# A change to a kernel

A Trainium2 kernel in raw Bass. Each change is traced through the code before it is run; then its result is given, and at the end why.

## The inputs

From the reference program:

~~~python
D_MODEL = 1024
BATCH = 1
SEQ = 256
DEPTH = 2
CHUNK = 64
EPS = 1e-6
ROPE_BASE = 10000.0
RET_HEADS = 4
RET_DIM = 128
RET_VDIM = 128
ATT_HEADS = 8
ATT_DIM = 64
ATT_LEFT_CHUNKS = 8
REL_CLIP = 128
REL_SIZE = CHUNK - 1 + REL_CLIP + 1
SB_HEADS = 16
SB_DIM = 64
SB_BLOCK = 128
N_EXPERTS = 16
N_GROUPS = 4
TOP_K = 2
D_EXPERT = 512
N_EVEN = (DEPTH + 1) // 2
N_ODD = DEPTH // 2
RET_W = RET_HEADS * RET_DIM
RET_VW = RET_HEADS * RET_VDIM
ATT_W = ATT_HEADS * ATT_DIM
EVEN_IN = 2 * RET_W + 2 * RET_VW + 3 * ATT_W
EVEN_MIX = RET_VW + ATT_W
EVEN_SPLITS = (RET_W, 2 * RET_W, 2 * RET_W + RET_VW, 2 * RET_W + 2 * RET_VW,
               2 * RET_W + 2 * RET_VW + ATT_W, 2 * RET_W + 2 * RET_VW + 2 * ATT_W)
SB_W = SB_HEADS * SB_DIM
ODD_IN = 3 * SB_W
HEAD_DIM = 64
ROPE_DIM = HEAD_DIM // 4
ROPE_THETA = 500000.0
Q_BLOCK = 128
FOX_HEADS = D_MODEL // (2 * HEAD_DIM)
NSA_HEADS = D_MODEL // (2 * HEAD_DIM)
NSA_KV_GROUPS = 2
NSA_HPG = NSA_HEADS // NSA_KV_GROUPS
def setup_inputs(seed=0):
    out = dict(first_inputs(seed))
    for name, value in second_inputs(seed + 1).items():
        if name != "x":
            out[name + "_2"] = value
    return out
def setup_inputs(seed=0):
    import zlib
    import numpy as np
    out = dict(_drawn_inputs(seed))
    spreads = {}
    factors = {'att_q_norm_g': 8.0,
     'att_k_norm_g': 3.837,
     'ev_cmp_pos_k_2': 29.431,
     'ev_cmp_pos_v_2': 4.089,
     'od_lambda_2': 8.0,
     'od_subln_g_2': 64.0,
     'att_rel_bias': 3.241}
    for name, (base, spread) in spreads.items():
        noise = np.random.default_rng([zlib.crc32(name.encode()), seed]).standard_normal(out[name].shape)
        drawn = base * np.exp(spread * noise) if base else spread * noise
        out[name] = __import__('jax').numpy.asarray(drawn.astype(out[name].dtype))
    for name, factor in factors.items():
        out[name] = (out[name] * factor).astype(out[name].dtype)
    return out
~~~

## The kernel

This version passes the check below. Parts that the changes do not touch are left out, as marked.

~~~python
import concourse.bass as bass
from concourse import mybir
from contextlib import ExitStack
import numpy as np
F32 = mybir.dt.float32
F32R = mybir.dt.float32r
I32 = mybir.dt.int32
ALU = mybir.AluOpType
ACT = mybir.ActivationFunctionType
AX = mybir.AxisListType
S, D = 256, 1024
TB = S // 128
KD = D // 128
CHUNK = 64
RET_HEADS, RET_DIM = 4, 128
ATT_HEADS = 8
HD = 64
EXPERTS, GROUPS, PER_GROUP, D_EXP = 16, 4, 4, 512
D_FF = 2816
EVEN_IN, ODD_IN, EV_IN, OD_IN = 3584, 3072, 2848, 3072
# ... lines 21 to 23 left out
RING = 3
TILE = 2048
SPLITS = 3
# ... lines 27 to 29 left out
FFN_STEPS = D_FF // FFN_STEP
PASSES = GROUPS
# ... lines 32 to 34 left out
MEM_ORDER = [("k", 0), ("v", 0), ("v", 1), ("k", 1)]
EVEN_ORDER = [0, 1, 4, 5, 2, 6, 3]
PASS_TILES = 6 * PER_GROUP
EV_ORDER = [3, 4, 5, 0, 1, 2]
class Count:
    def __init__(self, sem, at=0):
        self.sem, self.at, self.n = sem, at, 0
    def up(self):
        self.n += 1
        return self.sem, 1
    def now(self):
        return self.sem, self.at + self.n
class Plan:
    def __init__(self):
        self.tiles, self.chunks, self.turns, self.splits = [], [], {}, []
# ... lines 50 to 54 left out
    def tile(self, user="pe", split=True):
# ... lines 56 to 59 left out
            t["order"] = self.pe_tiles
# ... lines 61 to 73 left out
            ready = ("weights_used", self.tiles[tile]["order"] + 1)
# ... lines 75 to 78 left out
        self.chunks.append(dict(q=len(self.chunks), tile=tile, ready=ready, evac=evac, done=self.evac[evac]))
        return len(self.chunks) - 1
    def turn(self, name, items):
        self.turns[name] = (self.n_turns, items)
        self.n_turns += items
def make_plan():
    p = Plan()
    st = {"ada": [], "mem": []}
# ... lines 87 to 97 left out
    def ada(count):
        for _ in range(count):
            j = len(st["ada"])
            st["ada"].append(p.tiles_of(2, user="sum" if j in SUMMED else "ada"))
# ... lines 102 to 104 left out
    def mem():
        st["mem"].append(p.tile(user="mem"))
# ... lines 107 to 117 left out
    for l in range(2):
        p.turn(f"mem{l}", KD)
    p.turn("a0h1", KD)
    for j in range(7):
        group("even_in", "act")
        ada(ADA_EVEN.count(j))
    ada(ADA_A0)
    for j in range(2):
# ... lines 126 to 132 stand in the diff
        group("odd_in", "act", then=mem if j == 1 else lambda: None)
        ada(1 <= j <= ADA_ODD)
# ... lines 135 to 141 stand in the diff
            st["cmp"] = p.tiles_of(2, split=False)
        group("ev_in", "act", min(512, EV_IN - 512 * j))
    p.turn("b0sparse", 8)
    p.turn("b0forget", 8)
    proj("ev_out", D, "dve")
    mem()
# ... lines 148 to 159 left out
def build(nc, a, out):
    plan, st = make_plan()
    tiles, chunks, turns = plan.tiles, plan.chunks, plan.turns
    ctx = ExitStack()
    with ctx:
# ... lines 165 to 176 left out
        X = sb("x_state", [128, TB, D])
        NB = sb("normed", [128, TB, D])
        PR = sb("projected", [128, TB * EVEN_IN])
        QK = sb("qk_features", [128, 16, S])
        AUX = sb("aux", [128, 3072])
# ... lines 182 to 186 left out
        CS = sb("constants", [128, a["consts"].shape[1]])
        GM = sb("feature_gains", [128, 12, KD])
        MOD = sb("modulation", [128, 2, 48])
        SCL = sb("gain_times_scale", [128, 4, KD])
# ... lines 191 to 195 left out
        RW = sb("router_w", [128, KD, EXPERTS])
        RB = sb("router_b", [128, EXPERTS])
        SCR = sb("scratch", [128, 8, 384])
        ST = sb("small", [128, 320])
        VAR = sb("variance", [128, 32])
        ROOT = sb("root", [128, 32])
        RSD = sb("reciprocal_root", [128, 32])
        SS = sb("square_sums", [128, 8])
        PART = sb("partial_variance", [128, 4])
        EPS_ = sb("epsilon", [128, 1])
# ... lines 206 to 219 left out
        ident, ones = CS[:, 0:128], CS[:, 256:384]
        before = CS[:, 128:256]
        strict = CS[:, 128:512]
        upto = CS[:, 512:640]
        after = CS[:, 640:768]
# ... lines 225 to 236 left out
        bias = AUX[:, :].rearrange("p (h n) -> p h n", h=ATT_HEADS)
        HT = QK[:, 0:8, :]
# ... lines 239 to 246 left out
        PS = ctx.enter_context(nc.psum_tensor("banks", [128, 8, 512], F32))
        B = [PS[:, i, :] for i in range(8)]
# ... lines 249 to 254 left out
        high_ready, split_ready = sem("weights_high_ready"), sem("weights_split")
        features_high, features_split = sem("features_high_ready"), sem("features_split")
        feature_turned, ffn_rows = sem("feature_transposed"), sem("ffn_rows_ready")
        weights_used = sem("weights_used")
        chunk_ready = sem("chunk_ready")
        by_name = {"weights_used": weights_used, "chunk_ready": chunk_ready}
        copied = {"act": sem("chunk_taken_by_act"), "dve": sem("chunk_taken_by_dve")}
        ada_used, ada_copied, ada_summed = sem("ada_weights_used"), sem("ada_strips_copied"), sem("ada_summed")
        mem_used, mem_taken = sem("mem_weights_used"), sem("mem_keys_values_taken")
        mod_ready = sem("mod_in_psum")
        mod_taken = sem("mod_taken")
        c_loaded = sem("c_and_a_chunk_loaded")
        turned = sem("transposed")
        turn_taken = [sem("transposed_taken_by_act"), sem("transposed_taken_by_dve")]
# ... lines 269 to 273 left out
        squares = sem("squares_summed")
        var_ready, root_ready, normed = sem("variance_ready"), sem("root_ready"), sem("normed")
        x_ready, consts_made = sem("x_ready"), sem("constants_made")
# ... lines 277 to 296 left out
        scales_ready, gains_loaded, b1_mixed = sem("scales_ready"), sem("gains_loaded"), sem("b1_mixed")
        ask_act, told_act = sem("asked_of_act"), sem("done_by_act")
        plan_ready = sem("routing_ready")
        router_ready = sem("router_products")
# ... lines 301 to 305 left out
        NAMES = ["silu", "hidden", "turned", "turned_high", "turned_split", "y_high", "y_taken", "scattered", "multiplied", "added",
                 "used"]
        moe = {n: sem("moe_" + n) for n in NAMES[:-1]}
# ... lines 309 to 323 left out
        rows_high, rows_by_vector = sem("token_rows_high"), sem("token_rows_by_vector")
        PRR, SCRR, AUXR, NBR = [rounded(name, n) for name, n in (("projected", 5632), ("scratch", 3072), ("aux", 3072),
                                                                 ("normed", TB * D))]
        YH = PRR[:, 0:4096]
        YL = [SCRR[:, 0:2048], AUXR[:, 0:2048]]
        NH = [SCRR[:, 2048:3072], AUXR[:, 2048:3072]]
        NL = [NBR[:, tb * D:(tb + 1) * D] for tb in range(TB)]
        CHOSEN = PRR[:, 4096:4352].rearrange("p (t n) -> p t n", t=TB)
        SEL = CHOSEN.bitcast(F32)
# ... lines 333 to 338 stand in the diff
        FUS = [PR[:, 1536 + 256 * i:1792 + 256 * i] for i in range(2)]
        HHL = PARTS[:, 0:4096].rearrange("p (i k n) -> p k i n", i=2, k=KD)
        FHH, FHL = PARTS[:, 4096:4608], PARTS[:, 4608:5120]
        def slot(n):
            return W[:, n % RING, :]
# ... lines 344 to 352 left out
            s = tiles[n]["split"]
            return [ap.rearrange("p (k n) -> p k n", k=k) for ap in (high(s), low(s))]
        HIGH_AHEAD, LOW_AHEAD = {"a0": (4, 5), "b0": ()}, {"a0": (4, 6), "b0": ()}
        PASS_ORDER = [("g", 0), ("u", 0), ("g", 1), ("u", 1), ("d", 0), ("g", 2), ("u", 2), ("d", 1),
# ... lines 357 to 382 left out
        class Pairs:
# ... lines 384 to 398 left out
            def item(self, i, P):
                name = self.name
                kind, p, b = name[:2], i, 0
# ... lines 402 to 476 left out
        def _(eng):
# ... lines 478 to 490 left out
            def load(n, src):
                for i in range(2):
                    free(n, i)
                    load_half(n, i, src)
# ... lines 495 to 498 left out
            def ada(count=1):
# ... lines 500 to 509 left out
                eng.wait_ge(weights_used, tiles[plan.splits[s]]["order"] + 1)
# ... lines 511 to 513 left out
            def mem():
                kind, l = MEM_ORDER[loaded_mems[0]]
                load(st["mem"][loaded_mems[0]], a[{"k": "ca_wk_2", "v": "ca_wv_2"}[kind]][l])
                loaded_mems[0] += 1
            def stream(name, w):
                for j, (ts, _) in enumerate(st[name]):
                    group(ts, w[j])
            mats = {"g": "exp_w_gate", "u": "exp_w_up", "d": "exp_w_down"}
            def expert_source(l, kind, group, e, half):
                w = a[mats[kind]][l].rearrange("(g e) i x p n -> g e i x p n", e=PER_GROUP)
                return w[group, e, half]
# ... lines 525 to 542 stand in the diff
                eng.wait_ge(plan_ready, 2 * l + 1)
                over = eng.value_load(FLAG[0:1, 0:1], min_val=0, max_val=1)
                group = eng.value_load(FLAG[0:1, 1:2], min_val=0, max_val=GROUPS - 1)
                with eng.If(over == 1):
                    eng.wait_ge(split_ready, 2 * (tiles[base + PASSES * PASS_TILES + SPLITS - 1]["split"] + 1))
                    for i, (kind, e) in enumerate(PASS_ORDER):
                        for half in range(2):
                            n = 2 * i + half
                            if n >= RING:
                                eng.wait_ge(ovf[l]["used"], n - RING + 1)
# ... lines 553 to 556 left out
            def feed_forward(l):
                base = st[f"ffn{l}"]
# ... lines 559 to 563 left out
                first_split = tiles[base]["split"]
                if tiles[base - 1]["user"] == "mem":
                    eng.wait_ge(mem_used, tiles[base - 1]["order"] + 1)
                with eng.Fori(0, (FFN_STEPS - 1) // 2) as it:
                    for j in range(6):
                        n = base + 2 + j
                        src = source(j % 3, it * 2 + 1 + j // 3)
# ... lines 571 to 627 left out
        def _(eng):
# ... lines 629 to 636 left out
                eng.wait_ge(split_ready, 2 * (tiles[n]["split"] + 1))
# ... lines 638 to 652 left out
            def stay_busy(bank, count):
                for _ in range(count):
                    eng.matmul(B[bank][:, :], FILL[:, :], FILL[:, :].unsqueeze(1).to_broadcast([128, 4, 128]),
                               start=True, stop=True, skip_group_check=True)
            def turn(name, source, busy=()):
                first, items = turns[name]
                for i in range(items):
                    x = first + i
                    if i >= 4 and busy:
                        stay_busy(4, busy[i - 4])
                    if x >= 4:
                        eng.wait_ge(turn_taken[x % 2], (x - 4) // 2 + 1)
                    for tb in range(TB):
                        mm = eng.transpose(B[x % 4][:, tb * 128:(tb + 1) * 128], source(i, tb), ident)
                    mm.then_inc(*trn.up())
            def turns_taken(name):
                first, items = turns[name]
                for e in range(2):
                    eng.wait_ge(turn_taken[e], (first + items) // 2)
# ... lines 672 to 719 left out
                              (high(tiles[t]["split"])[:, 0:4 * n], low(tiles[t]["split"])[:, 0:4 * n])]
# ... lines 721 to 730 left out
            def project(name, width=lambda j: 512, between=lambda j: None, fresh=None, halfway=lambda j: None):
                for j, (ts, qs) in enumerate(st[name]):
                    group(ts, qs, width(j), None if j else fresh, lambda: halfway(j))
                    between(j)
            def ada_part(j, i, bank):
                if j in IN_SPLITS:
                    n = IN_SPLITS.index(j)
                    if i == 0:
                        eng.wait_ge(chunk_loaded[n], 16 + 32)
                    w = (IN_HIGH, IN_LOW)[i][:, (len(st["even_in"]) * 2 - 3 + n) % SPLITS, :]
                else:
                    t = st["ada"][j][i]
                    loaded(t)
                    w = slot(t)
                w = w.rearrange("p (k n) -> p k n", k=4)
                for k in range(4):
                    mm = eng.matmul(B[bank][32 * k:32 * (k + 1), :], CF[:, 4 * i + k:4 * i + k + 1].to_broadcast([128, 32]),
                                    w[:, k, :], start=i == 0, stop=i == 1, skip_group_check=True)
                mm.then_inc(ada_used, 1)
            def ada_parts(j, bank):
                for i in range(2):
                    ada_part(j, i, bank)
            def modulate(j, bank, after=0, at=0):
                acc, bank = ACC[j % 2], B[bank]
                if j in SUMMED:
                    column = ones[:, 0:1]
                    eng.wait_ge(ada_summed, 2 * (tiles[st["ada"][j][1]]["order"] + 1))
                else:
                    column = one_in_32
                    eng.wait_ge(ada_copied, STRIPS.index(j) + 1)
                if after:
                    eng.wait_ge(mod_taken, after)
                if (j % 12) // 2 in (2, 5):
                    mm = eng.matmul(bank[:, :], column.to_broadcast([128, 128]), acc, start=True, stop=True)
                else:
                    for i in range(4):
                        mm = eng.matmul(bank[:, at + i:at + i + 1], acc[:, i * 128:(i + 1) * 128], column,
                                        start=True, stop=True)
                mm.then_inc(mod_ready, 1)
# ... lines 770 to 785 left out
            def turn_normed(name, busy=()):
                normed_n[0] += 1
                eng.wait_ge(normed, normed_n[0])
                turn(name, lambda i, tb: NB[:, tb, i * 128:(i + 1) * 128], busy)
# ... lines 790 to 978 left out
            def scatter(m, taken, sources):
                for c in range(4):
                    h, tb = c // 2, c % 2
                    backs = [BACK[:, back * S + tb * 128:back * S + (tb + 1) * 128] for back, _ in sources]
                    for i, (_, y) in enumerate(sources):
                        eng.matmul(B[4 + c][:, :], backs[i], YH[:, y * D + h * 512:y * D + (h + 1) * 512],
                                   start=i == 0, stop=False)
                    if c == 0:
                        eng.wait_ge(m["y_taken"], taken)
                    for i, (_, y) in enumerate(sources):
# ... lines 989 to 1001 stand in the diff
                eng.matmul(B[7][:, 4:8], ones, hot[:, 0, :], start=True, stop=False)
                eng.matmul(B[7][:, 4:8], before, hot[:, 1, :], start=False, stop=True)
                eng.matmul(B[7][:, 8:12], ones, hot[:, 0, :], start=True, stop=False)
                eng.matmul(B[7][:, 8:12], ones, hot[:, 1, :], start=False, stop=True).then_inc(router_ready, 1)
# ... lines 1006 to 1013 stand in the diff
                combine_weights()
                stay_busy(0, 6)
                eng.wait_ge(mod_taken, 16 + 8 * l)
                first_split = tiles[base]["split"]
                with eng.Fori(0, PASSES) as p:
                    def wait_tile(i):
                        eng.wait_ge(split_ready, p * 2 * PASS_TILES + 2 * (first_split + i + 1))
                        return high(first_split + i), low(first_split + i)
                    experts_pass(moe, p + PASSES * l, p + 5 * l, wait_tile, False)
# ... lines 1023 to 1118 left out
                            mm.then_inc(feature_turned, 2)
                    features_wait(RET_HEADS)
# ... lines 1121 to 1134 stand in the diff
            turn_normed("a1h1", (2, 2, 2, 2))
            def in_odd(j):
                if 2 <= j:
                    modulate(14 + j, 2 + j % 2, 13 + j)
# ... lines 1139 to 1142 left out
            eng.wait_ge(mod_taken, 20)
            P1 = pview(ODD_IN)
            eng.wait_ge(copied["act"], chunks[st["odd_in"][-1][1][-1]]["done"])
# ... lines 1146 to 1148 left out
            def stick_scores(t):
# ... lines 1150 to 1152 left out
                for to, keys, asks in ((slice(0, 256), slice(0, 128), slice(0, 256)),
                                       (slice(256, 384), slice(128, 256), slice(128, 256))):
                    for e in range(2):
                        rows = slice(HD * e, HD * (e + 1))
# ... lines 1157 to 1160 left out
            for t in range(STICKS + 2):
# ... lines 1162 to 1173 left out
                if t >= 2:
# ... lines 1175 to 1180 left out
                    for e in range(2):
                        h, rows = 2 * (t - 2) + e, slice(HD * e, HD * (e + 1))
                        v = [P1[:, jb, 2048 + HD * h:2048 + HD * (h + 1)] for jb in range(TB)]
                        eng.matmul(B[6][rows, 0:256], v[0], A[:, e, 0:256], start=True, stop=False)
                        mm = eng.matmul(B[6][rows, 128:256], v[1], A[:, e, 256:384], start=False, stop=True)
                    mm.then_inc(stick_valued, 1)
                if t in (2, 4, 6, 8):
                    modulate(19 + t // 2, 7, 19 + t // 2)
# ... lines 1189 to 1198 stand in the diff
            HC = ST[:, 0:60]
            def sparse_source(i, tb):
# ... lines 1201 to 1297 left out
                s0, f0 = tiles[base]["split"], FFN_STEPS * l
# ... lines 1299 to 1364 left out
        def _(eng):
# ... lines 1366 to 1375 left out
            def splits(end):
                while at_split[0] < end:
                    s = at_split[0]
                    at_split[0] += 1
                    t = tiles[plan.splits[s]]
                    for i in range(2):
                        eng.wait_ge(w_loaded[t["slot"]][i], t["loaded"])
                        if s >= SPLITS and i == 0:
                            eng.wait_ge(weights_used, tiles[plan.splits[s - SPLITS]]["order"] + 1)
                        eng.activation(half_of(high(s), i, t["size"]), half_of(slot(t["n"]), i, t["size"]), ACT.Copy)\
                           .then_inc(high_ready, 1)
# ... lines 1387 to 1391 left out
            def take_turned(name, dst, affine=None, split=False):
                first, items = turns[name]
                for i in range(items):
                    x = first + i
                    if x % 2 == 0:
                        eng.wait_ge(turned, x + 1)
                        if affine is None or affine(i) is None:
                            ins = eng.activation(dst(i), B[x % 4][:, 0:S], ACT.Copy)
                        else:
                            g, s = affine(i)
                            if s is None:
                                ins = eng.activation(dst(i), B[x % 4][:, 0:S], ACT.Copy, scale=g)
                            else:
                                ins = eng.activation(dst(i), B[x % 4][:, 0:S], ACT.Identity, scale=g, bias=s)
                        ins.then_inc(turn_taken[0], 1)
                    if split and i % 2 == 1:
                        high_features(i - 1, 2, (x + 1) // 2)
# ... lines 1409 to 1423 left out
                    last = min(end, tiles[ts[1]]["split"] + 3)
# ... lines 1425 to 1428 left out
            sq, warmed = [0], [0]
            def warm(function):
                warmed[0] += 1
                eng.activation(WARM[:, warmed[0] - 1:warmed[0]], EPS_[:, :], function)
            def square(dst, src, at):
                sq[0] += 1
                eng.activation(dst, src, ACT.Square, accum_out=SS[:, at:at + 1]).then_inc(squares, 1)
# ... lines 1436 to 1442 left out
            def norm_x(n):
                warm(ACT.Sqrt)
                for tb in range(TB):
                    if n:
                        eng.wait_ge(x_ready, 2 * n - 1 + tb)
                    elif tb == 0:
                        eng.wait_ge(x_loaded, 16)
                    square(NB[:, tb, :], X[:, tb, :], tb)
                    if n:
                        eng.wait_ge(squares, sq[0])
                        eng.activation(ROOT[:, tb:tb + 1], SS[:, tb:tb + 1], ACT.Sqrt, scale=1.0 / D, bias=EPS_[:, :])\
                           .then_inc(root_ready, 1)
# ... lines 1455 to 1460 stand in the diff
                eng.wait_ge(squares, sq[0])
                eng.activation(ROOT[:, to:to + 1], SS[:, sums:sums + 1], ACT.Sqrt, scale=1.0 / D,
                               bias=PART[:, part:part + 1]).then_inc(root_ready, 1)
            def norm_rows(places):
                seen = set()
                for i, (bank, h, tb, ready) in enumerate(places):
# ... lines 1467 to 1487 left out
            def norm_project(name, done):
                qs = [(q, j, tb) for j, (_, pair_) in enumerate(st[name]) for tb, q in enumerate(pair_)]
                warm(ACT.Sqrt)
                for j, (ts, _) in enumerate(st[name]):
                    splits(tiles[ts[1]]["split"] + 3)
                norm_rows(chunk_places(qs))
                norm_new_x(done)
            def await_ask():
                asked[0] += 1
                eng.wait_ge(ask_act, asked[0])
# ... lines 1498 to 1568 left out
            def experts_pass(m, P, G, l, y, used_at, high_at, exact):
# ... lines 1570 to 1615 left out
                eng.wait_ge(m["used"], used_at(2 * PLACE["d", 3] + 1))
                for h in range(2):
# ... lines 1618 to 1636 stand in the diff
                        for x in range(2):
                            eng.wait_ge(w_loaded[t["slot"]][x], t["loaded"] + p * (16 * PASS_TILES // RING))
                            if x == 0:
                                eng.wait_ge(weights_used, p * PASS_TILES + (t["order"] - SPLITS + 1))
                            eng.activation(half_of(high(t["split"]), x), half_of(slot(t["n"]), x), ACT.Copy)\
# ... lines 1642 to 1648 left out
            def feature(i):
                return HT[:, i, :]
            def copy_ada(j, bank):
                eng.wait_ge(ada_used, 2 * (STRIPS.index(j) + 1))
                eng.activation(ACC[j % 2], B[bank][:, :], ACT.Copy).then_inc(ada_copied, 1)
            def take_mem(m, halves):
                kind, l = MEM_ORDER[m]
# ... lines 1656 to 1679 left out
            end = tiles[st["even_in"][-1][0][1]]["split"] + 1
# ... lines 1681 to 1686 left out
                last = min(end, tiles[ts[1]]["split"] + 3)
# ... lines 1688 to 1711 left out
            def in_a0(t):
# ... lines 1713 to 1718 left out
                if t <= 3:
                    copy_ada(10 + t, 6)
                if t == 3:
                    eng.wait_ge(ada_used, 2 * (STRIPS.index(IN_SPLITS[-1]) + 1))
            copy_ada(9, 6)
            attention(Pairs("a0", P0), HIGH_AHEAD["a0"], in_a0)
# ... lines 1725 to 1737 stand in the diff
            take_project("odd_in", lambda j, tb: P1[:, tb, j * 512:(j + 1) * 512],
                         tiles[st["odd_in"][-1][0][1]]["split"] + 1)
            take_turned("a1qk", lambda i: QK[:, i, :], lambda i: (HD ** -0.5, None) if i < 8 else None)
            eng.preload_act_table_set("natural_log_exp_and_others")
            for t in range(STICKS + 3):
                if t < STICKS:
                    eng.wait_ge(stick_scored, t + 1)
                    g = stick_logs_at(t)
                    eng.activation(g, stick_banks(t), ACT.Abs).then_inc(*done.up())
                    eng.wait_ge(*done.now())
                    eng.activation(g, g, ACT.Exp, scale=-1.0).then_inc(*done.up())
                    eng.wait_ge(*done.now())
                    eng.activation(g, g, ACT.Ln, bias=1.0).then_inc(stick_log, 1)
# ... lines 1751 to 1755 left out
                if 2 <= t < STICKS + 2:
                    eng.wait_ge(stick_valued, t - 1)
                    eng.activation(HH[:, t - 2, :], B[6][:, 0:S], ACT.Copy).then_inc(stick_high, 1)
# ... lines 1759 to 1767 stand in the diff
            P2 = pview(EV_IN)
            first_split = tiles[st["ev_in"][0][0][0]]["split"]
            for j, (ts, qs) in enumerate(st["ev_in"]):
                lo = 512 * EV_ORDER[j]
                splits(first_split + (4, 6, 8, 10, 11, 12)[j])
                if j == 4:
                    eng.wait_ge(gates_summed, 1)
                    eng.activation(CT, B[2][:, 0:S], ACT.Copy).then_inc(gates_copied, 1)
                if j == 5:
                    eng.wait_ge(cmp_dve, 4)
                    eng.activation(ST[:, 60:120], ST[:, 60:120], ACT.Tanh, scale=0.7978845608028654).then_inc(cmp_act, 1)
# ... lines 1779 to 1797 left out
            for e in range(2):
                rows = slice(HD * e, HD * (e + 1))
# ... lines 1800 to 1810 left out
                s = tiles[st[f"caq{l}"][0]]["split"]
# ... lines 1812 to 1820 left out
            def feed_forward(l):
# ... lines 1822 to 1824 left out
                splits(tiles[st[f"caq{l}"][0]]["split"] + 5)
                base, f0 = tiles[st[f"ffn{l}"]], FFN_STEPS * l
# ... lines 1827 to 1859 left out
                end = tiles[st[f"ffn{l}"] + 3 * FFN_STEPS - 1]["order"] + 1
# ... lines 1861 to 1885 left out
        def _(eng):
            vec = Count(vec_done)
            V = eng.tensor_tensor
            told, roots, sqn = [0], [0], [0]
            def settle():
                eng.wait_ge(*vec.now())
# ... lines 1892 to 1894 left out
            def wide(ap, *shape):
                return ap.to_broadcast(list(shape))
# ... lines 1897 to 1900 left out
            def splits(end):
                while at_split[0] < end:
                    s = at_split[0]
                    at_split[0] += 1
                    n = plan.splits[s]
                    for i in range(2):
                        eng.wait_ge(high_ready, 2 * s + i + 1)
                        low_half(s, n, i, tiles[n]["size"])
# ... lines 1909 to 1912 left out
            def take_turned(name, dst, affine=None, split=False):
# ... lines 1914 to 1937 left out
            def normalise(src):
# ... lines 1939 to 1942 left out
                ins.then_inc(normed, 1)
            def norm_x():
                sqn[0] += TB
                for tb in range(TB):
                    roots[0] += 1
                    eng.wait_ge(root_ready, roots[0])
                    eng.reciprocal(RSD[:, tb:tb + 1], ROOT[:, tb:tb + 1]).then_inc(*vec.up())
# ... lines 1950 to 1963 stand in the diff
                        tmp = PR[:, (q % 4) * 512:(q % 4 + 1) * 512]
                        V(tmp, B[4 + q % 4][:, :], GB[:, gate, j * 512:(j + 1) * 512], ALU.mult).then_inc(copied["dve"], 1)
# ... lines 1966 to 1971 stand in the diff
            taken = copied["dve"]
            def low_parts(count, gain=None, first=0):
# ... lines 1974 to 1990 left out
            def add_normed(gain, places, done, new=True):
                seen = set()
                for i, (bank, h, tb) in enumerate(places):
# ... lines 1994 to 1997 left out
                    to = slice(h * 512, (h + 1) * 512)
                    V(NB[:, tb, to], B[bank][:, :], GB[:, gain, to], ALU.mult).then_inc(taken, 1)
                    if tb in seen:
# ... lines 2001 to 2005 left out
                        for x in range(2):
                            to = slice(x * 512, (x + 1) * 512)
# ... lines 2008 to 2026 left out
                splits(tiles[st[name][1][0][1]]["split"] + 3)
# ... lines 2028 to 2119 left out
            def copy_ada(j, bank):
                eng.wait_ge(ada_used, 2 * (STRIPS.index(j) + 1))
                eng.tensor_copy(ACC[j % 2], B[bank][:, :]).then_inc(ada_copied, 1)
# ... lines 2123 to 2128 left out
                    acc, t = ACC[j % 2], tiles[st["ada"][j][k // 4]]
# ... lines 2130 to 2144 left out
            def ada_take(j, bank, at=0):
                l, i = j // 12, j % 12
                if i == 4:
                    eng.wait_ge(gates_loaded, 16 * (l + 1))
                eng.wait_ge(mod_ready, j + 1)
                bank, to = B[bank], MOD[:, l, 4 * i:4 * i + 4]
                ada_taken[0] += 1
                if i // 2 in (2, 5):
                    g = GB[:, int(i // 2 == 5), (i % 2) * 512:(i % 2 + 1) * 512]
                    V(g, bank[:, :], g, ALU.add).then_inc(mod_taken, 1)
                else:
                    V(to, bank[:, at:at + 4], ABF[:, l, 4 * i:4 * i + 4], ALU.add).then_inc(mod_taken, 1)
                if i in (3, 9):
                    n = 2 * l + i // 6
                    eng.wait_ge(mod_taken, ada_taken[0])
                    at = 8 + 24 * (i // 6)
                    eng.scalar_tensor_tensor(out=SCL[:, n, :], in0=MOD[:, l, at:at + 8], scalar=1.0, in1=GM[:, n, :],
                                             op0=ALU.add, op1=ALU.mult).then_inc(scales_ready, 1)
            def route(l):
# ... lines 2164 to 2193 left out
                V(hot, mark, wide(gid.unsqueeze(2), 128, TB, GROUPS), ALU.is_equal).then_inc(groups_chosen, 1)
                base, rest = ST[:, 232:234], ST[:, 234:236]
                eng.tensor_scalar(base, gid, 8.0, float(SLOTS), ALU.add, ALU.mult).then_inc(*vec.up())
                settle()
                eng.tensor_scalar(rest, base, -1.0, float(SLOTS * (GROUPS - 1)), ALU.mult, ALU.add).then_inc(*vec.up())
                G = [SCR[:, tb, 0:64].rearrange("p (g j i) -> p g j i", g=4, j=4) for tb in range(TB)]
                E = [SCR[:, 2 + tb, 0:64].rearrange("p (g j i) -> p g j i", g=4, j=4) for tb in range(TB)]
                other = [wide(v4(sel)[:, tb].unsqueeze(2), 128, 4, 4, 4) for tb in range(TB)]
# ... lines 2202 to 2209 stand in the diff
                eng.tensor_reduce(pos, rk, AX.X, ALU.add).then_inc(*vec.up())
                settle()
                late, slot_in = ST[:, 230:232], ST[:, 236:238]
                eng.scalar_tensor_tensor(out=late, in0=pos, scalar=float(SLOTS), in1=rest, op0=ALU.is_ge, op1=ALU.mult)\
                   .then_inc(*vec.up())
                V(slot_in, pos, base, ALU.add).then_inc(*vec.up())
# ... lines 2216 to 2325 left out
            def add_scattered(m, l, n0):
                for c in range(4):
# ... lines 2328 to 2332 left out
                    eng.wait_ge(m["multiplied"], n)
                    xs = X[:, tb, h * 512:(h + 1) * 512]
# ... lines 2335 to 2352 stand in the diff
                        t = tiles[first["n"] + i]
                        for x in range(2):
                            eng.wait_ge(high_ready, p * 2 * PASS_TILES + (2 * t["split"] + x + 1))
                            low_half(t["split"], t["n"], x)
                    experts_pass(moe, p + PASSES * l, p + 5 * l, p,
                                 lambda i: p * PASS_TILES + (first["order"] + i + 1), low_at, False)
# ... lines 2359 to 2365 left out
            def feature(i):
# ... lines 2367 to 2389 left out
            def in_even(j):
# ... lines 2391 to 2404 left out
                if j == 3:
                    eng.wait_ge(a0_squared, 4)
                    for x in range(2):
                        for tb in range(TB):
                            to = 16 * tb + 8 * x
# ... lines 2410 to 2428 left out
            def in_a0(t):
# ... lines 2430 to 2439 left out
                if t == 1:
                    for i in range(2):
                        parts[0] += 2
                        eng.wait_ge(features_high, parts[0])
                        hl, hh = [ap[:, 2 * i:2 * i + 2, :].rearrange("p k n -> p (k n)") for ap in (HL, HH)]
                        V(hl, B[2 + i][:, :], hh.bitcast(F32), ALU.subtract).then_inc(features_split, 2)
# ... lines 2446 to 2455 stand in the diff
            def in_odd(j):
                if j >= 2:
                    ada_take(14 + j, 2 + j % 2)
            eng.tensor_scalar(minus_upto, before, 1.0, None, ALU.subtract).then_inc(*vec.up())
            eng.tensor_scalar(minus_ones, ones, -1.0, None, ALU.mult).then_inc(*vec.up())
            eng.tensor_copy(stick_ident, ident).then_inc(*vec.up())
            eng.tensor_scalar(stick_mask, strict, 1.0, 2.0 ** 100, ALU.subtract, ALU.mult).then_inc(*vec.up())
# ... lines 2463 to 2467 left out
            for t in range(STICKS + 3):
# ... lines 2469 to 2474 left out
                if 2 <= t < STICKS + 2:
                    eng.wait_ge(stick_high, t - 1)
                    V(HL[:, t - 2, :], B[6][:, 0:S], HH[:, t - 2, :].bitcast(F32), ALU.subtract).then_inc(stick_split, 1)
                if t < STICKS:
                    ada_steps(2)
                if t in (2, 4, 6, 8):
# ... lines 2481 to 2489 stand in the diff
            P2 = pview(EV_IN)
            ANG, N_, CSB = SCR[:, 0, 0:32], SCR[:, 0, 32:64], SCR[:, 4, 0:32]
# ... lines 2492 to 2646 left out
                s = tiles[st[f"caq{l}"][0]]["split"]
# ... lines 2648 to 2654 left out
                splits(tiles[st[f"caq{l}"][0]]["split"] + 5)
# ... lines 2656 to 2823 left out
    lead, (rows, columns) = w.shape[:-2], w.shape[-2:]
    blocks, steps = columns // width, rows // (256 * tiles)
    w = w.reshape(lead + (tiles, 2, steps, 128, blocks, width))
    at = len(lead)
    order = tuple(range(at)) + tuple(at + i for i in (4, 0, 1, 3, 2, 5))
# ... lines 2829 to 2851 left out
    rows = [g("norm1_g")[0], g("norm2_g")[0], g("norm1_g")[1], g("norm2_g")[1]]
# ... lines 2853 to 2863 left out
    at = np.clip(np.arange(S)[:, None] - np.arange(S)[None, :], -(CHUNK - 1), 128) + CHUNK - 1
# ... lines 2865 to 2881 left out
~~~

## The check

Each version is built for the chip and then run in the instruction-level simulator with its race detector on. The run must end, and the outputs must be finite and agree with the reference within bounds. A version can fail by a data race, a semaphore race, a deadlock, NaN or inf, wrong values, a read of memory that it has not written, or a refusal by the build. The simulator fills memory that was never written with NaN and refuses most reads of bytes that still belong to an earlier tile.

## Change 1, to the kernel above

~~~diff
--- before.py
+++ after.py
@@ -126,7 +126,7 @@
         ada(j)
         group("even_out", "dve")
     ada(ADA_OUT - 1)
-    p.turn("a0h2", KD)
+    p.turn("a0raw", 4)
     experts(0)
     p.turn("a1h1", KD)
     for j in range(6):
@@ -135,7 +135,7 @@
     p.turn("a1qk", 16)
     ada(ADA_A1)
     proj("odd_out", D, "dve")
-    p.turn("a1h2", KD)
+    p.turn("a1raw", 4)
     experts(1)
     for j in EV_ORDER:
         if j == EV_ORDER[-1]:
@@ -333,6 +333,8 @@
         SLOT_ROWS = PR[:, 5640:6664]
         BACK = PRR[:, 4352:5632]
         WSL = PR[:, 5632:5636]
+        RWG = PR[:, 6664:6792].rearrange("p (k n) -> p k n", k=KD)
+        ROUTER_SHIFT = PR[:, 6792:6808]
         FSG = [PR[:, 256 * i:256 * (i + 1)] for i in range(2)]
         FHE = PR[:, 512:1024]
         FGS = [PR[:, 1024 + 256 * i:1280 + 256 * i] for i in range(2)]
@@ -525,18 +527,17 @@
             def experts(l):
                 base = st[f"moe{l}"]
                 first_split = tiles[base]["split"]
-                for n in range(base - RING, base):
-                    if "split" in tiles[n]:
-                        eng.wait_ge(split_ready, 2 * tiles[n]["split"] + 2)
-                    else:
-                        eng.wait_ge({"ada": ada_used, "mem": mem_used}[tiles[n]["user"]], tiles[n]["order"] + 1)
-                with eng.Fori(0, PASSES) as g:
+                for i, (kind, e) in enumerate(PASS_ORDER):
+                    for half in range(2):
+                        load(base + 2 * i + half, expert_source(l, kind, 0, e, half))
+                with eng.Fori(0, PASSES - 1) as g:
                     for i, (kind, e) in enumerate(PASS_ORDER):
                         for half in range(2):
                             n = base + 2 * i + half
-                            src = expert_source(l, kind, g, e, half)
+                            src = expert_source(l, kind, g + 1, e, half)
+                            done = 2 * (first_split + 2 * i + half - RING + PASS_TILES)
                             for x in range(2):
-                                eng.wait_ge(split_ready, 2 * (first_split + 2 * i + half - RING) + x + 1 + g * 2 * PASS_TILES)
+                                eng.wait_ge(split_ready, done + x + 1 + g * 2 * PASS_TILES)
                                 load_half(n, x, src)
             def overflow(l):
                 base = st[f"moe{l}"]
@@ -989,13 +990,36 @@
                         mm = eng.matmul(B[4 + c][:, :], backs[i], YL[h][:, y * 512:(y + 1) * 512],
                                         start=False, stop=i == len(sources) - 1)
                     mm.then_inc(m["scattered"], 1)
+            def shift_products(l):
+                for k in range(KD):
+                    mm = eng.matmul(B[2][:, 0:EXPERTS], MOD[:, l, 24 + k:25 + k].to_broadcast([128, 128]), RW[:, k, :],
+                                    start=k == 0, stop=k == KD - 1)
+            def turn_raw(tb, first, rows):
+                eng.wait_ge(x_ready, rows)
+                for h in range(2):
+                    for k in range(4):
+                        at = (4 * h + k) * 128
+                        mm = eng.transpose(B[first + h][:, k * 128:(k + 1) * 128], X[:, tb, at:at + 128], ident)
+                    mm.then_inc(*trn.up())
             def route(l):
-                for tb in range(TB):
+                eng.wait_ge(scales_ready, 3 * l + 3)
+                normed_n[0] += TB
+                turn_raw(0, 2, 4 * l + 1)
+                if l == 0:
+                    ada_part(15, 0, 5)
+                    eng.wait_ge(mod_taken, 15)
+                turn_raw(1, 0, 4 * l + 2)
+                seen = turns[f"a{l}raw"][0] // 2
+                for tb, taken in enumerate(turn_taken):
                     for k in range(KD):
-                        mm = eng.matmul(B[6][:, tb * 16:(tb + 1) * 16], HT[:, k, tb * 128:(tb + 1) * 128], RW[:, k, :],
+                        if k % 4 == 0:
+                            eng.wait_ge(taken, seen + k // 4 + 1)
+                        mm = eng.matmul(B[6][:, tb * 16:(tb + 1) * 16], HT[:, k, tb * 128:(tb + 1) * 128], RWG[:, k, :],
                                         start=(k == 0), stop=(k == KD - 1))
-                mm.then_inc(router_ready, 1)
-                stay_busy(0, 5)
+                    mm.then_inc(router_ready, 1)
+                if l == 0:
+                    ada_part(15, 1, 5)
+                stay_busy(0, 0 if l == 0 else 5)
                 hot = ST[:, 256:264].rearrange("p (t g) -> p t g", t=TB)
                 eng.wait_ge(groups_chosen, l + 1)
                 eng.matmul(B[7][:, 0:4], before, hot[:, 0, :], start=True, stop=True)
@@ -1006,8 +1030,10 @@
             def experts(l):
                 route(l)
                 base = st[f"moe{l}"]
-                stay_busy(0, 8)
-                eng.wait_ge(rows_by_vector, 5 * l + 1)
+                if l == 0:
+                    modulate(15, 7, at=260)
+                stay_busy(0, 2 if l == 0 else 4)
+                eng.wait_ge(rows_by_vector, 6 * l + 2)
                 gather(5 * l)
                 turn_rows(5 * l)
                 eng.wait_ge(plan_ready, 2 * l + 2)
@@ -1121,14 +1147,13 @@
             attention(Pairs("a0", P0), in_a0)
             eng.wait_ge(mod_taken, 13)
             eng.wait_ge(out_split, PAIR_OUTS["a0"])
-            eo = [q for _, qs in st["even_out"] for q in qs]
-            project("even_out", halfway=lambda j: modulate(14, 1, at=4) if j else ada_parts(14, 0))
-            eng.wait_ge(copied["dve"], chunks[eo[1]]["done"])
-            ada_parts(15, 6)
-            eng.wait_ge(mod_taken, 15)
-            turn_normed("a0h2")
-            turns_taken("a0h2")
-            modulate(15, 7, at=260)
+            def within_out(j):
+                if j == 0:
+                    ada_parts(14, 0)
+                    shift_products(0)
+                else:
+                    modulate(14, 1, at=4)
+            project("even_out", halfway=within_out)
             experts(0)
             eng.wait_ge(moe["multiplied"], 2)
             mem_steps(16, [half_of(B[5], i, 512) for i in range(2)])
@@ -1189,10 +1214,7 @@
             stay_busy(0, 11)
             eng.wait_ge(mod_taken, 24)
             eng.wait_ge(stick_split, STICKS)
-            project("odd_out")
-            stay_busy(0, 13)
-            turn_normed("a1h2")
-            turns_taken("a1h2")
+            project("odd_out", halfway=lambda j: None if j else shift_products(1))
             experts(1)
             P2 = pview(EV_IN)
             LF = ST[:, 0:256].rearrange("p (t n) -> p t n", t=TB)
@@ -1455,6 +1477,19 @@
                 if not n:
                     eng.wait_ge(squares, sq[0])
                     take_root(SS, TB, D)
+            def norm_and_take_raw(l):
+                warm(ACT.Sqrt)
+                for tb in range(TB):
+                    eng.wait_ge(x_ready, 4 * l + 1 + tb)
+                    square(NB[:, tb, :], X[:, tb, :], tb)
+                    eng.wait_ge(squares, sq[0])
+                    eng.activation(ROOT[:, tb:tb + 1], SS[:, tb:tb + 1], ACT.Sqrt, scale=1.0 / D, bias=EPS_[:, :])\
+                       .then_inc(root_ready, 1)
+                    if tb == 0:
+                        for h in range(2):
+                            eng.wait_ge(turned, turns[f"a{l}raw"][0] + h + 1)
+                            eng.activation(HT[:, 4 * h:4 * h + 4, 0:128], B[2 + h].rearrange("p (k n) -> p k n", k=4), ACT.Copy)\
+                               .then_inc(turn_taken[0], 1)
             def root_of(sums, part, to):
                 roots[0] += 1
                 eng.wait_ge(var_ready, roots[0])
@@ -1618,19 +1653,24 @@
                     ins = eng.activation(YH[:, bass.ds(y * D + h * 512, 512)], B[h][:, :], ACT.Copy)
                 ins.then_inc(m["y_high"], 1)
             def experts(l):
+                first = tiles[st[f"moe{l}"]]
                 for tb in range(TB):
-                    ins = eng.activation(NH[tb], NB[:, tb, :], ACT.Copy)
-                ins.then_inc(rows_high, 1)
-                first = tiles[st[f"moe{l}"]]
-                splits(first["split"] + SPLITS)
-                eng.wait_ge(router_ready, 2 * l + 1)
-                eng.activation(ST[:, 0:32], B[6][:, 0:32], ACT.Sigmoid).then_inc(*told.up())
+                    eng.wait_ge(normed, 3 * l + tb + 3)
+                    eng.activation(NH[tb], NB[:, tb, :], ACT.Copy).then_inc(rows_high, 1)
+                    if tb == 0:
+                        warm(ACT.Sigmoid)
+                await_ask()
+                eng.activation(ST[:, 0:32], ST[:, 0:32], ACT.Sigmoid).then_inc(*told.up())
+                if l == 0:
+                    copy_ada(15, 5)
+                splits(first["split"] + 2)
                 take_rows(5 * l)
                 take_gathered(5 * l, l, 0)
                 eng.wait_ge(xg_taken, 36 * l + 4)
                 high_gathered(0)
-                eng.wait_ge(rows_by_vector, 5 * l + 5)
+                eng.wait_ge(rows_by_vector, 6 * l + 6)
                 high_gathered(1)
+                splits(first["split"] + SPLITS)
                 with eng.Fori(0, PASSES) as p:
                     def high_at(i):
                         t = tiles[first["n"] + i]
@@ -1725,13 +1765,11 @@
             splits(tiles[st["even_out"][-1][0][1]]["split"])
             copy_ada(14, 0)
             take_project("even_out", None, tiles[st["even_out"][-1][0][1]]["split"] + 1)
-            norm_x(1)
-            copy_ada(15, 6)
-            eng.wait_ge(scales_ready, 2)
-            take_turned("a0h2", feature, lambda i: (SCL[:, 1, i:i + 1], MOD[:, 0, 24 + i:25 + i]))
+            splits(tiles[st["moe0"]]["split"] + 1)
+            norm_and_take_raw(0)
             experts(0)
             norm_x(2)
-            eng.wait_ge(scales_ready, 3)
+            eng.wait_ge(scales_ready, 4)
             take_turned("a1h1", feature, lambda i: (SCL[:, 2, i:i + 1], MOD[:, 1, i:i + 1]), True)
             take_mem(0, B[5].rearrange("p (a n) -> p a n", a=2))
             P1 = pview(ODD_IN)
@@ -1759,9 +1797,7 @@
                 if t >= STICKS:
                     splits(at_split[0] + 1)
             take_project("odd_out", None)
-            norm_x(3)
-            eng.wait_ge(scales_ready, 4)
-            take_turned("a1h2", feature, lambda i: (SCL[:, 3, i:i + 1], MOD[:, 1, 24 + i:25 + i]))
+            norm_and_take_raw(1)
             experts(1)
             norm_whole_x(8)
             take_features(KD, lambda k: GM[:, 4, k:k + 1])
@@ -1950,14 +1986,42 @@
                     settle()
                     ins = eng.tensor_scalar(NB[:, tb, :], X[:, tb, :], RSD[:, tb:tb + 1], None, ALU.mult)
                 ins.then_inc(normed, 1)
+            def norm_and_take_raw(l):
+                sqn[0] += TB
+                for tb in range(TB):
+                    roots[0] += 1
+                    eng.wait_ge(root_ready, roots[0])
+                    eng.reciprocal(RSD[:, tb:tb + 1], ROOT[:, tb:tb + 1]).then_inc(*vec.up())
+                    settle()
+                    eng.tensor_scalar(NB[:, tb, :], X[:, tb, :], RSD[:, tb:tb + 1], None, ALU.mult).then_inc(normed, 1)
+                    if tb == 0:
+                        for h in range(2):
+                            eng.wait_ge(turned, turns[f"a{l}raw"][0] + h + 3)
+                            eng.tensor_copy(HT[:, 4 * h:4 * h + 4, 128:256], B[h].rearrange("p (k n) -> p k n", k=4))\
+                               .then_inc(turn_taken[1], 1)
+            def fold_gains(l):
+                eng.wait_ge(scales_ready, 3 * l + 2)
+                V(RWG, RW[:, :, :], wide(SCL[:, 2 * l + 1, :].unsqueeze(2), 128, KD, EXPERTS), ALU.mult).then_inc(*vec.up())
+                eng.tensor_copy(ROUTER_SHIFT, B[2][:, 0:EXPERTS]).then_inc(scales_ready, 1)
+            def take_logits(l):
+                for tb in range(TB):
+                    eng.wait_ge(router_ready, 3 * l + tb + 1)
+                    to = slice(tb * EXPERTS, (tb + 1) * EXPERTS)
+                    ins = eng.scalar_tensor_tensor(out=ST[:, to], in0=B[6][:, to], scalar=RSD[:, tb:tb + 1],
+                                                   in1=ROUTER_SHIFT, op0=ALU.mult, op1=ALU.add)
+                ins.then_inc(ask_act, 1)
+            def low_rows(l, tb):
+                eng.wait_ge(rows_high, 2 * l + tb + 1)
+                V(NL[tb], NB[:, tb, :], NH[tb].bitcast(F32), ALU.subtract).then_inc(rows_by_vector, 1)
             def project(name, end=len(plan.splits), between=lambda j: None, before=lambda j: None):
                 for j, (ts, _) in enumerate(st[name]):
                     before(j)
                     splits(min(end, tiles[ts[1]]["split"] + 3))
                     between(j)
-            def add_projected(name, gate, end=len(plan.splits)):
+            def add_projected(name, gate, end=len(plan.splits), ahead=lambda j: None, behind=lambda j: None):
                 for j, (ts, qs) in enumerate(st[name]):
                     splits(min(end, tiles[ts[1]]["split"] + 3))
+                    ahead(j)
                     for tb, q in enumerate(qs):
                         c = chunks[q]
                         eng.wait_ge(by_name[c["ready"][0]], c["ready"][1])
@@ -1966,6 +2030,7 @@
                         eng.wait_ge(copied["dve"], c["done"])
                         xs = X[:, tb, j * 512:(j + 1) * 512]
                         V(xs, xs, tmp, ALU.add).then_inc(*((x_ready, 1) if j == 1 else vec.up()))
+                    behind(j)
             def finish_x():
                 for tb in range(TB):
                     eng.memset(FINI[:, tb:tb + 1], 0.0).then_inc(x_ready, 1)
@@ -2202,8 +2267,9 @@
                 own = [wide(v4(sel)[:, tb].unsqueeze(3), 128, 4, 4, 4) for tb in range(TB)]
                 for tb in range(TB):
                     V(E[tb], other[tb], own[tb], ALU.is_equal).then_inc(*vec.up())
+                low_rows(l, 1)
                 eng.wait_ge(groups_chosen, l + 1)
-                eng.wait_ge(router_ready, 2 * l + 2)
+                eng.wait_ge(router_ready, 3 * l + 3)
                 rk, pos = ST[:, 204:212].rearrange("p (t g) -> p t g", t=TB), ST[:, 212:214]
                 V(rk, B[7][:, 0:8].rearrange("p (t g) -> p t g", t=TB), hot, ALU.mult).then_inc(*vec.up())
                 settle()
@@ -2335,18 +2401,16 @@
                     V(xs, xs, TMP[c % 2], ALU.add).then_inc(m["added"], 1)
                 eng.wait_ge(m["added"], n0 + 4)
             def experts(l):
-                eng.wait_ge(rows_high, l + 1)
-                for tb in range(TB):
-                    ins = V(NL[tb], NB[:, tb, :], NH[tb].bitcast(F32), ALU.subtract)
-                ins.then_inc(rows_by_vector, 1)
                 first = tiles[st[f"moe{l}"]]
-                splits(first["split"] + SPLITS)
+                low_rows(l, 0)
+                take_logits(l)
+                route(l)
                 if l == 0:
                     ada_take(15, 7, 260)
-                route(l)
                 take_gathered(5 * l, l, 1)
                 low_gathered(5 * l)
                 copy_back(5 * l, 0)
+                splits(first["split"] + SPLITS)
                 eng.wait_ge(backs_copied, 5 * l + 1)
                 with eng.Fori(0, PASSES) as p:
                     def low_at(i):
@@ -2446,10 +2510,13 @@
                 if t <= 5:
                     ada_take(8 + t, 7 if t <= 4 else 1)
             attention(Pairs("a0", P0), LOW_AHEAD["a0"], in_a0)
-            add_projected("even_out", 0, tiles[st["even_out"][-1][0][1]]["split"] + 1)
-            ada_take(14, 1, 4)
-            norm_x()
-            take_turned("a0h2", feature, lambda i: (SCL[:, 1, i:i + 1], MOD[:, 0, 24 + i:25 + i]))
+            def in_even_out(j):
+                if j:
+                    ada_take(14, 1, 4)
+                    splits(tiles[st["moe0"]]["split"] + 1)
+            add_projected("even_out", 0, tiles[st["even_out"][-1][0][1]]["split"] + 1, in_even_out,
+                          lambda j: None if j else fold_gains(0))
+            norm_and_take_raw(0)
             experts(0)
             norm_x()
             take_turned("a1h1", feature, lambda i: (SCL[:, 2, i:i + 1], MOD[:, 1, i:i + 1]), True)
@@ -2481,9 +2548,8 @@
                     ada_take(19 + t // 2, 7)
                 if t >= STICKS:
                     splits(at_split[0] + 1)
-            add_projected("odd_out", 0)
-            norm_x()
-            take_turned("a1h2", feature, lambda i: (SCL[:, 3, i:i + 1], MOD[:, 1, 24 + i:25 + i]))
+            add_projected("odd_out", 0, behind=lambda j: None if j else fold_gains(1))
+            norm_and_take_raw(1)
             experts(1)
             norm_whole_x()
             low_parts(KD, lambda k: GM[:, 4, k:k + 1])
~~~

### Trace

1. Hunks in order.
- Plan: `a0h2` and `a1h2` (8 items each) become `a0raw` and `a1raw` (4 each).
- Views: `RWG` and `ROUTER_SHIFT` at PR columns 6664:6808.
- Weight loader: group 0 is loaded ahead, then PASSES - 1 loop trips.
- PE: `shift_products` into B[2], `turn_raw` into B[2]/B[3] and B[0]/B[1], router matmuls with RWG into B[6], `ada_part(15, ., 5)` into B[5], `modulate(15, 7, at=260)` moved behind `route`, `rows_by_vector` waits 6l+2.
- PE call sites: the `eo[1]` wait, `turn_normed` and `turns_taken` go.
- ACT: `norm_and_take_raw`; `experts` waits `normed`, asks and Sigmoid on ST; `copy_ada(15, 5)`; splits in two parts.
- DVE: `norm_and_take_raw`, `fold_gains`, `take_logits`, `low_rows`, hooks in `add_projected`, `ada_take(15, 7, 260)` after `route`.

2. PR width: TB * EVEN_IN = 2 * 3584 = 7168 columns, and 6808 fits. `tmp` uses columns 0:2048, so `fold_gains` in the middle of `add_projected` does not overlap it. For odd_in, P1 spans 6144 columns, below 6664. These views are clear.

3. Does `scales_ready` agree? `ada_take` raises it at i = 3 and 9: j = 3 gives 1, j = 9 gives 2. `fold_gains(0)` waits 2 and raises it to 3, j = 15 to 4, j = 21 to 5; `fold_gains(1)` waits 5 and raises it to 6. PE waits 3l+3 = 3 and 6, and ACT's a1h1 waits 4. All consistent.

4. `normed`: ACT waits 3l+tb+3, that is 3, 4, then 6, 7. The increments are two earlier ones if `normalise` runs once for the memory rows (its call is left out) plus a0h1, then 3, 4 from raw0, 5 from a1h1, 6, 7 from raw1. The numbers fit that reading.

5. Turns: an item count of 4 gives ACT two and DVE two. ACT waits `first + h + 1`, DVE `first + h + 3`, and PE raises `trn` four times in that order. PE then waits both `turn_taken` counts at seen+1 and seen+2. The next turn's own bank waits name the wrong reader (DVE read B[0], ACT read B[2]), but `route` has already waited for both engines, which closes it.

6. B[2] between `shift_products` and `turn_raw(0, 2, ...)`: DVE copies `ROUTER_SHIFT` from B[2] and raises `scales_ready`, and `eng.wait_ge(scales_ready, 3 * l + 3)` stands ahead of the transposes. For the copy's own input, `fold_gains` runs after the j = 0 chunks were awaited. The halfway hook precedes the end of group 0, and the Trainium skill's tensor engine page has matmuls completing in program order. Ordered.

7. B[0] and B[1] before `turn_raw(1, 0, ...)`: `copy_ada(14, 0)` is covered by `ada_copied` inside `modulate(14, ...)`, and B[1]'s reader by `eng.wait_ge(mod_taken, 15)`. Ordered for l = 0.

8. B[5]: is it free when `ada_part(15, 0, 5)` writes it? DVE reads output chunks with `V(tmp, B[4 + q % 4][:, :], ...)`. Even_in has seven groups with a chunk for each tb, so q = 0..13; the memory and ada entries printed take tiles, not chunks. Part of the plan is left out, but nothing printed adds a chunk between. Hence even_out is q = 14, 15, 16, 17 in banks 6, 7, 4, 5. This agrees with the old lines, which waited for `eo[1]` and then wrote bank 6.
So bank 5 holds q = 17: j = 1, tb = 1, the last chunk.

9. What orders PE's write behind that read? PE issues `turn_raw(0, 2, 4 * l + 1)`, which waits `x_ready` >= 1, then `ada_part(15, 0, 5)`. On DVE, `x_ready` reaches 1 at the add for j = 1, tb = 0 (q = 16). Only afterwards does DVE await q = 17 and read B[5]; `x_ready` reaches 2 after that read.
PE's wait for 2 is inside `turn_raw(1, 0, 4 * l + 2)`, which comes after the ada part. `eng.wait_ge(mod_taken, 15)` also comes later, and its increment is in `in_even_out(1)`, ahead of the chunk reads.
Inside `ada_part`, `loaded(t)` awaits weights; their ring slot is freed by splits or earlier ada use, not by DVE's read of chunk 17. Nothing printed closes this.

10. Effect: the four matmuls write all four 32-partition strips of B[5] over 512 columns with `start=i == 0`. They can collide with DVE's read of the same bytes, or overwrite the last output chunk before it is added to X. The Trainium skill's PSUM page says a TensorE write and a VectorE read of one bank and quadrant together raise a collision and spoil the read.

11. B[7] next. The old order took `ada_take(15, 7, 260)` before `route` on DVE. Now DVE's route reads `B[7][:, 0:8]` after `router_ready` 3l+3. PE, having issued those counts, goes on to `modulate(15, 7, at=260)`, which waits for the strip copy (`ada_copied`, as `copy_ada(15, 5)` is the producer) and no DVE event after the counts. Columns differ, 0:12 against 260:264, but the bank and partitions are the same. The PSUM page counts disjoint columns of one bank as a collision too. This is a second unordered pair.

12. `rows_by_vector`: two from `low_rows` plus the former four later ones give six per layer; waits 6l+2 and 6l+6 match. `rows_high` is two per layer and `low_rows` waits 2l+tb+1. PE's gather needs count 2, raised in DVE's `route` before its `router_ready` 3l+3 wait, and PE raises that before gathering. No cycle.

13. Ask order: DVE does `low_rows(l, 0)`, needing ACT's first NH, then `take_logits`, which asks ACT. ACT meanwhile does NH[1], needing `normed` already raised, then awaits. B[6] is read by DVE per tb: the tb = 0 half may be read while PE's tb = 1 matmuls write columns 16:32 of the same bank. `router_ready` is raised after each tb, so `take_logits` at tb = 0 waits 3l+1 while PE proceeds into B[6] for tb = 1, held only by DVE's earlier turn copies. That is a third same-bank pair, with disjoint columns.

14. Loader: trip g = 0, item 0, x = 0 waits 2 * (first_split - 3 + 24) + 1, the split of tile 21 of group 0, which used that slot (24 tiles, ring 3). Last trip g = 2 loads group 3. Counts agree.

15. Weighing: counters and loader hold. Three PSUM accesses are unordered, the B[5] overwrite being the first met and the one that overlaps in bytes; B[6] and B[7] share banks only. It is possible on some schedules and logically unordered on all, so a race report is forecast ahead of wrong values. The remaining doubt is the omitted plan lines and the detector's view of bank sharing.

Verdict before the run: it fails with a data race (chance of passing: 18 in 100).

### Result

The version failed with a data race.

~~~text
PsumBankConflict: PSUM bank conflict (core 0): DVE READ(banks) and the earlier PE WRITE(banks) both use PSUM bank 5, partitions 0-31, and nothing orders them: the earlier instruction is PE instruction #749 and engine DVE is only synchronized with PE instructions through #740.
Prior Instruction I-2607 :  PE Matmult wait:S[weights_loaded0b]>=240 out=[dt.float32@banks_set+2560:[[4096, 32], [1, 512]]] in=[dt.float32@weight_ring_set:[[6144, 128], [1, 512]], dt.float32@c_features_set:[[8, 128], [0, 32]]] start_tensor_calc=True stop_tensor_calc=False tile_size=(128, 32) tile_position=(0, 0) 
Current Instruction I-10715 : DVE TensorTensor wait:S[weights_used]>=18 out=[dt.float32@projected_set+512:[[7168, 128], [1, 512]]] in=[dt.float32@banks_set+2560:[[4096, 128], [1, 512]], dt.float32@row_gains_set+512:[[3072, 128], [1, 512]]] op=AluOpType.mult  update:S[chunk_taken_by_dve]++1
~~~

## Trying a fix

Steps 8 and 9 found it: PE #749, the first `ada_part(15, 0, 5)` matmul, writes bank 5 while DVE's I-10715 reads chunk 17 there after `weights_used` >= 18. The old chunk wait must return, now for chunk 17. Steps 11 and 13's bank 7 and 6 pairs are closed too.

~~~diff
--- before.py
+++ after.py
@@ -1007,4 +1007,5 @@
                 turn_raw(0, 2, 4 * l + 1)
                 if l == 0:
+                    eng.wait_ge(copied["dve"], chunks[st["even_out"][-1][1][-1]]["done"])
                     ada_part(15, 0, 5)
                     eng.wait_ge(mod_taken, 15)
@@ -1020,4 +1021,5 @@
                 if l == 0:
                     ada_part(15, 1, 5)
+                    modulate(15, 7, at=260)
                 stay_busy(0, 0 if l == 0 else 5)
                 hot = ST[:, 256:264].rearrange("p (t g) -> p t g", t=TB)
@@ -1031,6 +1033,4 @@
                 route(l)
                 base = st[f"moe{l}"]
-                if l == 0:
-                    modulate(15, 7, at=260)
                 stay_busy(0, 2 if l == 0 else 4)
                 eng.wait_ge(rows_by_vector, 6 * l + 2)
@@ -2006,5 +2006,5 @@
             def take_logits(l):
                 for tb in range(TB):
-                    eng.wait_ge(router_ready, 3 * l + tb + 1)
+                    eng.wait_ge(router_ready, 3 * l + 2)
                     to = slice(tb * EXPERTS, (tb + 1) * EXPERTS)
                     ins = eng.scalar_tensor_tensor(out=ST[:, to], in0=B[6][:, to], scalar=RSD[:, tb:tb + 1],
@@ -2405,7 +2405,7 @@
                 low_rows(l, 0)
                 take_logits(l)
-                route(l)
                 if l == 0:
                     ada_take(15, 7, 260)
+                route(l)
                 take_gathered(5 * l, l, 1)
                 low_gathered(5 * l)
~~~

PE writes bank 5 only after DVE has read chunk 17. `take_logits` reads bank 6 after both token blocks. `modulate(15, 7, at=260)` runs before the `groups_chosen` wait and DVE takes it before `route`, so bank 7 alternates. The chain take_logits, ACT's copy, modulate, ada_take has no cycle, as PE needs nothing from DVE's `route` before modulate. Semaphore totals stay. The left-out gather and ring code remain the main doubt. Chance of passing: 77 in 100.

The patched version passed the check.

The pass confirms the `copied["dve"]` wait ahead of bank 5's write; the patched version was not run on a chip. It cures the fault. The cause's "The old chunk wait must return" is too strong: putting `ada_part(15, 0, 5)` behind `turn_raw(1, 0, 4 * l + 2)` would also order it. The patch gives up reading the first logits during the second block's matmuls, and taking part 15 after DVE's `route`. The bank 6 and 7 hunks were not tested alone.

## Why change 1 failed

The deciding rule, in the message and the Trainium skill's PSUM page, is that two engines on one bank and quadrant must be ordered. Before the change, part 15 went to bank 6 behind `eng.wait_ge(copied["dve"], chunks[eo[1]]["done"])`. The change dropped that wait and named another bank. On a chip, the write could spoil the read or, with `start=i == 0`, overwrite the chunk if the two met (not run).

The trace in hindsight. The forecast was right; steps 8 and 9 decided it. Step 5 is wrong in one example: `turn` waits for ACT before bank 2, and ACT is the engine that read bank 2. Besides bank 0, the bank whose wait names the wrong reader is bank 3, which ACT read and for which `turn` waits on DVE. The waits in `route` cover it as well. Step 4 (`normalise` calls), step 8 (plan lines) and step 9 (`loaded`) rested on left-out lines; the message bears out the bank of step 8 and the missing order of step 9.

The failing run stopped at bank 5, so it did not test steps 11 and 13, and both are likely only. The patched version orders both pairs, but it was run with all its hunks together, so its pass does not show that either pair would have been reported.

To carry over. When a matmul is moved ahead of waits or given another PSUM bank, find the last access by another engine to the same bank and quadrants (for the chunks here, bank `4 + q % 4`). Check that a wait ahead of the matmul, directly or through a chain of waits, orders it after that access, and not only after the chunk before it.
